# Transformer trunk: convolution mixer, gated feed-forward layers and decayed causal attention

A Trainium2 kernel in Tile, and a series of changes to it. Each change is traced through the code, then its result is given.

The activations stay transposed as eight [128, 512] tiles, and, the small `wf` product aside, each fp32 product with a dense weight is made of three FP32r matmuls over `hi` and `lo` halves. In the dense stages a `Line` lists the weight units: a `One` gives one output tile through 48 matmuls, and a `Seven` gives two output tiles through seven half-size products, with sums formed on GpSimd and VectorE. `Line.use` traces loads into `raw` and splits into `w` ahead of the matmuls, `operands` builds the moving side from `sum` tiles, and results accumulate in the `mm` and `st` PSUM banks. Attention runs between the dense stages with other pools and interleaves projection matmuls with scores, softmax and value products. Tile derives waits from tile accesses and slots, while `in_order`, `ordered` and `tc.issue_after` only add scheduling edges.

## The inputs

The reference program's inputs, by name, type and shape:

~~~text
x: float32 [1, 512, 1024]
attn_norm: float32 [2, 1024]
ffn_norm: float32 [2, 1024]
a_w_in: float32 [1, 1024, 3072]
a_conv: float32 [1, 3, 1024]
a_w_out: float32 [1, 1024, 1024]
kv_norm: float32 [1024]
w_kvf: float32 [1024, 2064]
b_f: float32 [16]
k_norm: float32 [64]
b_w_qg: float32 [1, 1024, 2048]
q_norm: float32 [1, 64]
b_w_out: float32 [1, 1024, 1024]
ffn_w_up: float32 [2, 1024, 5632]
ffn_conv: float32 [2, 3, 2816]
ffn_w_down: float32 [2, 2816, 1024]
~~~

## The kernel

This version passes the check below.

~~~python
from contextlib import ExitStack, contextmanager
import concourse.bass as bass
import concourse.tile as tile
from concourse import mybir
from concourse._compat import with_exitstack
F32 = mybir.dt.float32
F32R = mybir.dt.float32r
BF16 = mybir.dt.bfloat16
AF = mybir.ActivationFunctionType
ALU = mybir.AluOpType
PSUM = bass.MemoryType.PSUM
DRAM = bass.MemoryType.DRAM
P = 128
T = 512
D = 1024
KT = D // P
HT = T // 2
H = 16
NP = H // 2
HD = 64
DFF = 2816
JT = DFF // P
NB = T // P
EPS = 1e-6
PG = {"mix": 0, "ffn0": 8, "kv": 16, "attn": 24, "ffn1": 32}
PC_A = 40
PC_F = (64, 64 + 66)
PC_QN = 196
PC_KN = 197
PC_BF = 198
NPAR = 208
C_ID = 0
C_MASK = 128
C_E = 256
C_ET = 384
NCST = 384 + 1024
@with_exitstack
def trunk(ctx: ExitStack, tc: tile.TileContext, x_t, a_in, a_out, up0, down0, wk, wv, wf, wqg, b_out,
          up1, down1, par, cst, out_t):
    nc = tc.nc
    const = ctx.enter_context(tc.tile_pool(name="const", bufs=1))
    misc = ctx.enter_context(tc.tile_pool(name="misc", bufs=8))
    small = ctx.enter_context(tc.tile_pool(name="small", bufs=3))
    normed_ = ctx.enter_context(tc.tile_pool(name="norm", bufs=16))
    banks = {n: ctx.enter_context(tc.tile_pool(name=n, bufs=b, space=PSUM))
             for n, b in (("mm", 2), ("st", 4), ("at", 2))}
    dram = ctx.enter_context(tc.tile_pool(name="dram", bufs=1, space=DRAM))
    pool = {}
    def stage(*sizes):
        pools = ExitStack()
        pool.clear()
        for name, bufs in sizes:
            pool[name] = pools.enter_context(tc.tile_pool(name=name, bufs=bufs))
        return pools
    count = [0]
    def new(pool, tag, shape, dtype, **kw):
        count[0] += 1
        return pool.tile(shape, dtype, tag=tag, name=f"{tag}_{count[0]}", **kw)
    def G(dtype=F32):
        return new(pool["g"], "g", [P, T], dtype)
    def M(dtype=F32):
        return new(misc, "m", [P, T], dtype)
    def N():
        return new(normed_, "n", [P, T], F32R)
    def W(dtype=F32):
        return new(pool["w"], "w", [P, 2 * T], dtype)
    def R():
        return new(pool["raw"], "raw", [P, 2 * T], F32)
    def S():
        return new(pool["sum"], "sum", [P, 2 * T], F32)
    turn = [0]
    def bank(name):
        return new(banks[name], name, [P, T], F32)
    def mmps():
        turn[0] += 1
        return bank(("mm", "mm", "st", "st", "st", "st")[turn[0] % 6])
    pr = const.tile([P, NPAR], F32, tag="pr", name="pr")
    cs = const.tile([P, C_ET], F32, tag="cs", name="cs")
    dense = (("raw", 4), ("sum", 3), ("g", 32), ("w", 13))
    pools = stage(*dense)
    x = [G() for _ in range(KT)]
    ones = const.tile([P, P], F32R, tag="ones", name="ones")
    nc.vector.memset(ones.bitcast(F32), 1.0)
    busy = G(F32R)
    nc.vector.memset(busy.bitcast(F32), 0.0)
    idle = bank("at")
    one1 = const.tile([P, 16], F32, tag="one1", name="one1")
    nc.vector.memset(one1, 1.0)
    ident = cs[:, C_ID:C_ID + P]
    def parts(raw, n):
        step = 2 * T if "w" in pool else T
        for c0 in range(0, n, step):
            c1 = min(n, c0 + step)
            if step > T:
                hi, lo = W(F32R), W(F32R)
            else:
                hi, lo = new(pool["whi"], "whi", [P, T], F32R), new(pool["wlo"], "wlo", [P, T], F32R)
            w = c1 - c0
            nc.scalar.copy(out=hi[:, :w], in_=raw[:, c0:c1])
            nc.vector.tensor_tensor(out=lo[:, :w], in0=raw[:, c0:c1], in1=hi[:, :w].bitcast(F32), op=ALU.subtract)
            yield from ((hi[:, c:c + P], lo[:, c:c + P]) for c in range(0, w, P))
    def weights(src):
        raw = R()
        nc.sync.dma_start(out=raw, in_=src)
        yield from parts(raw, D)
    def mac(ps, lh, rh, first, last):
        for h in range(2):
            f = slice(h * T // 2, (h + 1) * T // 2)
            go, end = first and h == 0, last and h == 1
            nc.tensor.matmul(ps[:, f], lhsT=lh[0], rhs=rh[0][:, f], start=go, stop=False, skip_group_check=True)
            nc.tensor.matmul(ps[:, f], lhsT=lh[0], rhs=rh[1][:, f], start=False, stop=False, skip_group_check=True)
            nc.tensor.matmul(ps[:, f], lhsT=lh[1], rhs=rh[0][:, f], start=False, stop=end, skip_group_check=True)
    class Line:
        def __init__(self, ahead, loads):
            self.units, self.loaded, self.ready = [], 0, 0
            self.cap, self.rawcap = ahead, loads
        def add(self, unit):
            unit.line, unit.at = self, len(self.units)
            self.units.append(unit)
            return unit
        def use(self, unit):
            need, k = 0, unit.at
            while k < len(self.units):
                need += self.units[k].size
                if need > self.cap and k > unit.at:
                    break
                k += 1
            need, n = 0, max(k, self.ready)
            while n < len(self.units):
                need += self.units[n].raws
                if need > self.rawcap:
                    break
                n += 1
            while self.loaded < n:
                self.units[self.loaded].load()
                self.loaded += 1
            while self.ready < k:
                self.units[self.ready].prepare()
                self.ready += 1
    class One:
        size, raws = 2, 1
        def __init__(self, src):
            self.src = src
        def load(self):
            self.raw = R()
            nc.sync.dma_start(out=self.raw, in_=self.src)
        def prepare(self):
            self.w = list(parts(self.raw, D))
    def gemm(unit, xs):
        unit.line.use(unit)
        ps = mmps()
        for k, w in enumerate(unit.w):
            mac(ps, w, xs[k], k == 0, k == KT - 1)
        return ps
    def gemm2(units, xs, hold=1):
        units[1].line.use(units[1])
        pss = [mmps() for _ in units]
        for ks in (range(KT - hold), range(KT - hold, KT)):
            for unit, ps in zip(units, pss):
                for k in ks:
                    mac(ps, unit.w[k], xs[k], k == 0, k == KT - 1)
        return pss
    def split(src, hi=None, lo=None, eng=None):
        hi = hi if hi is not None else G(F32R)
        lo = lo if lo is not None else G(F32R)
        nc.scalar.copy(out=hi, in_=src)
        (eng or nc.vector).tensor_tensor(out=lo, in0=src, in1=hi.bitcast(F32), op=ALU.subtract)
        return hi, lo
    def scaled_split(src, gain, at=None):
        hi, lo = at or (G(F32R), G(F32R))
        chain["split"] = nc.scalar.activation(out=hi, in_=src, func=AF.Copy, scale=gain)
        chain["low"] = nc.vector.scalar_tensor_tensor(out=lo, in0=src, scalar=gain, in1=hi.bitcast(F32),
                                                      op0=ALU.mult, op1=ALU.subtract)
        return hi, lo
    chain = {}
    def ordered(ins, to):
        if to is not None:
            tc.add_manual_dep(ins.ins, to.ins.name,
                              mybir.DependencyInfo(mybir.DependencyClass.NoSync, mybir.DependencyReason.DATA),
                              reason="table set")
        return ins
    @contextmanager
    def in_order(*engines):
        traced = nc.cur_bb.bb.instructions
        n = len(traced)
        yield
        for eng in engines:
            own = [i for i in list(traced)[n:] if i.engine == eng.engine]
            for a, b in zip(own[:-1], own[1:]):
                tc.add_manual_dep(b, a.name, mybir.DependencyInfo(mybir.DependencyClass.NoSync,
                                                                  mybir.DependencyReason.DATA), reason="in order")
    def use_exp_ln():
        ins = nc.scalar.preload_act_table_set("natural_log_exp_and_others")
        chain["set"] = ordered(ins, chain.get("silu"))
    def act_el(**kw):
        chain["exp"] = ordered(nc.scalar.activation(**kw), chain["set"])
    def act_silu(**kw):
        chain["silu"] = ordered(nc.scalar.activation(**kw), chain.get("exp"))
    def rsqrt(out, v, n, tmp):
        a, b = tmp
        act_el(out=a[:n], in_=v[:n], func=AF.Ln)
        act_el(out=a[:n], in_=a[:n], func=AF.Exp, scale=-0.5)
        nc.scalar.activation(out=b[:n], in_=a[:n], func=AF.Square)
        nc.vector.scalar_tensor_tensor(out=b[:n], in0=v[:n], scalar=-0.5, in1=b[:n], op0=ALU.mult, op1=ALU.mult)
        nc.vector.scalar_tensor_tensor(out=out[:n], in0=b[:n], scalar=1.5, in1=a[:n], op0=ALU.add, op1=ALU.mult)
    class Norm:
        def __init__(self, gain):
            self.gain = PG[gain]
            self.acc = None
            self.xs = []
        def add(self, k):
            self.split(k)
            self.square(k)
        def split(self, k):
            g = self.gain + k
            self.xs.append(scaled_split(x[k], pr[:, g:g + 1], (N(), N())))
        def square(self, k, eng=None):
            sq = M()
            nc.scalar.activation(out=sq, in_=x[k], func=AF.Square)
            if self.acc is not None:
                (eng or nc.gpsimd).tensor_tensor(out=sq, in0=sq, in1=self.acc, op=ALU.add)
            self.acc = sq
        def finish(self):
            ps = bank("at")
            hi, lo = split(self.acc, M(F32R), M(F32R))
            nc.tensor.matmul(ps, lhsT=ones, rhs=hi, start=True, stop=False)
            nc.tensor.matmul(ps, lhsT=ones, rhs=lo, start=False, stop=True)
            v = new(const, "v1", [P, T], F32, bufs=1)
            r = new(const, "r", [P, T], F32, bufs=1)
            nc.vector.tensor_scalar(out=v, in0=ps, scalar1=1.0 / D, scalar2=EPS, op0=ALU.mult, op1=ALU.add)
            rsqrt(r, v, P, (M(), M()))
            return r, v
    def blocks(t, n=HT):
        return t.rearrange("p (a c) -> p a c", c=n)
    def operands(f):
        t, v = S(), blocks(f)
        tv = blocks(t)
        nc.vector.tensor_tensor(out=tv[:, 0:2], in0=v[:, 0:4:3], in1=v[:, 1:2].to_broadcast([P, 2, HT]),
                                op=ALU.subtract)
        nc.vector.tensor_tensor(out=tv[:, 2], in0=tv[:, 1], in1=v[:, 0], op=ALU.add)
        nc.vector.tensor_tensor(out=tv[:, 3], in0=tv[:, 2], in1=v[:, 2], op=ALU.subtract)
        ops = {}
        for names, src in (("57", tv[:, 0:2]), ("13", v[:, 0:4:3]), ("64", tv[:, 2:4])):
            hi, lo = G(F32R), G(F32R)
            nc.scalar.copy(out=blocks(hi), in_=src)
            nc.vector.tensor_tensor(out=blocks(lo), in0=src, in1=blocks(hi).bitcast(F32), op=ALU.subtract)
            for h, n in enumerate(names):
                ops[n] = hi[:, h * HT:(h + 1) * HT], lo[:, h * HT:(h + 1) * HT]
        g = G(F32R)
        nc.scalar.copy(out=g[:, 0:HT], in_=v[:, 2])
        nc.vector.tensor_tensor(out=g[:, HT:T], in0=v[:, 2], in1=g[:, 0:HT].bitcast(F32), op=ALU.subtract)
        ops["2"] = g[:, 0:HT], g[:, HT:T]
        return ops
    class Seven:
        size, raws = 7, 2
        def __init__(self, src, n):
            self.n, self.src = n, src
            self.b = n * P
        def load(self):
            b = self.b
            self.raw = R(), R()
            for h, r in enumerate(self.raw):
                nc.sync.dma_start(out=r[:, 0:2 * b], in_=self.src[:, 2 * h * b:2 * (h + 1) * b])
        def prepare(self):
            b, (r0, r1) = self.b, self.raw
            s, s2 = S(), S()
            nc.gpsimd.tensor_tensor(out=blocks(s[:, 0:2 * b], b), in0=blocks(r0[:, 0:2 * b], b),
                                    in1=blocks(r1[:, b:2 * b], b).to_broadcast([P, 2, b]), op=ALU.add)
            nc.gpsimd.tensor_tensor(out=s2[:, 0:b], in0=s[:, 0:b], in1=r0[:, b:2 * b], op=ALU.add)
            nc.gpsimd.tensor_tensor(out=s2[:, b:2 * b], in0=s2[:, 0:b], in1=r1[:, 0:b], op=ALU.add)
            self.w = {}
            for names, raw in (("75", s), ("14", r0), ("63", s2), ("2", r1)):
                n = len(names) * b
                hi = W(F32R)
                lo = hi[:, n:2 * n] if len(names) == 1 else W(F32R)
                nc.scalar.copy(out=hi[:, 0:n], in_=raw[:, 0:n])
                nc.vector.tensor_tensor(out=lo[:, 0:n], in0=raw[:, 0:n], in1=hi[:, 0:n].bitcast(F32), op=ALU.subtract)
                for h, m in enumerate(names):
                    self.w[m] = hi[:, h * b:(h + 1) * b], lo[:, h * b:(h + 1) * b]
        def go(self, names, xs, ks):
            l, r = slice(0, HT), slice(HT, T)
            for m in names:
                ps = {"1": self.b0[:, l], "2": self.b0[:, l], "5": self.b0[:, r], "3": self.b0[:, r],
                      "7": self.b1[:, l], "4": self.b1[:, l], "6": self.b1[:, r]}[m]
                for p in ks:
                    c = slice(p * P, (p + 1) * P)
                    wh, wl = (z[:, c] for z in self.w[m])
                    xh, xl = xs[p][m]
                    nc.tensor.matmul(ps, lhsT=wh, rhs=xh, start=m in "57" and p == 0, stop=False, skip_group_check=True)
                    nc.tensor.matmul(ps, lhsT=wh, rhs=xl, start=False, stop=False, skip_group_check=True)
                    nc.tensor.matmul(ps, lhsT=wl, rhs=xh, start=False, stop=p == self.n - 1, skip_group_check=True)
        def early(self, xs, ks):
            if 0 in ks:
                self.b0, self.b1 = mmps(), mmps()
                self.s = M()
                self.v = M()
            last = self.n - 1 in ks
            for m in "5761":
                self.go(m, xs, ks)
                if last and m == "5":
                    nc.scalar.copy(out=self.s[:, 0:HT], in_=self.b0[:, HT:T])
                if last and m == "7":
                    nc.scalar.copy(out=self.s[:, HT:T], in_=self.b1[:, 0:HT])
                    nc.gpsimd.tensor_tensor(out=self.s[:, 0:HT], in0=self.s[:, 0:HT], in1=self.s[:, HT:T], op=ALU.add)
            if last:
                nc.scalar.copy(out=self.v[:, HT:T], in_=self.b0[:, 0:HT])
                nc.vector.tensor_tensor(out=self.v[:, 0:HT], in0=self.v[:, HT:T], in1=self.b1[:, HT:T], op=ALU.subtract)
                nc.gpsimd.tensor_tensor(out=self.v[:, HT:T], in0=self.s[:, 0:HT], in1=self.v[:, 0:HT], op=ALU.add)
        def late(self, xs):
            self.go("342", xs, range(self.n))
    def added(sv, old, new_):
        l, r = slice(0, HT), slice(HT, T)
        (o0, o1), (x0, x1) = old, new_
        nc.gpsimd.tensor_tensor(out=o0[:, r], in0=o0[:, r], in1=sv.v[:, l], op=ALU.add)
        nc.vector.tensor_tensor(out=x1, in0=o1, in1=sv.v, op=ALU.subtract)
        nc.vector.tensor_tensor(out=x1[:, l], in0=x1[:, l], in1=sv.b1[:, l], op=ALU.subtract)
        return o0
    def conv(src, col):
        y = M()
        nc.scalar.activation(out=y, in_=src, func=AF.Copy, scale=pr[:, col + 2:col + 3])
        nc.vector.scalar_tensor_tensor(out=y[:, 1:T], in0=src[:, 0:T - 1], scalar=pr[:, col + 1:col + 2],
                                       in1=y[:, 1:T], op0=ALU.mult, op1=ALU.add)
        nc.vector.scalar_tensor_tensor(out=y[:, 2:T], in0=src[:, 0:T - 2], scalar=pr[:, col:col + 1],
                                       in1=y[:, 2:T], op0=ALU.mult, op1=ALU.add)
        return y
    def back(m, src=None):
        t = new(misc, "ld", [P, T], F32, bufs=3)
        nc.sync.dma_start(out=t, in_=(src or xsp)[m])
        return t
    def project(src, hs, norm, pss):
        for m in range(KT):
            if m < len(pss):
                ps = pss[m]
            else:
                ps = gemm(src[m], hs)
            old = back(m)
            x[m] = G()
            nc.vector.tensor_tensor(out=x[m], in0=ps, in1=old, op=ALU.add)
            if norm is not None:
                norm.add(m)
            nc.sync.dma_start(out=xsp[m], in_=x[m])
    class Project:
        def __init__(self, line, src, n):
            self.n = n
            self.sevens = [line.add(Seven(z, n)) for z in src]
        def run(self, xs, norm, last=False, hold=False, old=None):
            n, sevens = self.n, self.sevens
            if hold:
                for sv in sevens[:2]:
                    sv.line.use(sv)
                    sv.early(xs, range(n - 1))
                for sv in sevens[:2]:
                    sv.early(xs, (n - 1,))
            for q, sv in enumerate(sevens):
                if not hold or q > 1:
                    sv.line.use(sv)
                    sv.early(xs, range(n))
                sv.late(xs)
                self.end(q, sv, norm, last, old)
        def end(self, q, sv, norm, last, src):
            l, r = slice(0, HT), slice(HT, T)
            m0, m1 = 2 * q, 2 * q + 1
            old = [back(m, src) for m in (m0, m1)]
            for m in (m0, m1):
                x[m] = G()
            o0 = added(sv, old, (x[m0], x[m1]))
            if last:
                nc.scalar.dma_start(out=out_t[m1], in_=x[m1])
            if last and q == KT // 2 - 1:
                for f, eng in ((r, nc.scalar), (l, nc.sync)):
                    nc.vector.tensor_tensor(out=x[m0][:, f], in0=sv.b0[:, f], in1=o0[:, f], op=ALU.add)
                    eng.dma_start(out=out_t[m0][:, f], in_=x[m0][:, f])
            else:
                nc.vector.tensor_tensor(out=x[m0], in0=sv.b0, in1=o0, op=ALU.add)
                if last:
                    nc.sync.dma_start(out=out_t[m0], in_=x[m0])
            for m in (m0, m1):
                if norm is not None:
                    norm.add(m)
                if not last:
                    nc.sync.dma_start(out=xsp[m], in_=x[m])
    def half(f, k):
        return f[:, (k % 2) * T:(k % 2 + 1) * T]
    def mixer(line, norm, nxt, first):
        tiles_ = {}
        for i, c in [(1, 0), (1, 1), (1, 2)] + [(i, c) for i in range(2, KT) for c in range(3)]:
            tiles_[i, c] = line.add(One(a_in[i, c]))
        out = Project(line, a_out, KT // 2)
        seq = ffn_line(line, up0, down0)
        bu = []
        for i in range(KT):
            ph, pc, pb = first if i == 0 else (None, None, None)
            if i == 1:
                ph = early
            elif i:
                ph = gemm(tiles_[i, 0], norm.xs)
            if i == 0:
                early = gemm(tiles_[1, 0], norm.xs)
                r, _ = norm.finish()
                r2 = M()
                nc.scalar.activation(out=r2, in_=r, func=AF.Square)
            hr = M()
            nc.vector.tensor_tensor(out=hr, in0=ph, in1=r2, op=ALU.mult)
            if pc is None:
                pc = gemm(tiles_[i, 1], norm.xs)
            ch = M()
            nc.vector.tensor_tensor(out=ch, in0=pc, in1=hr, op=ALU.mult)
            u = conv(ch, PC_A + 3 * i)
            nc.gpsimd.tensor_tensor(out=u, in0=u, in1=r, op=ALU.mult)
            if pb is None:
                pb = gemm(tiles_[i, 2], norm.xs)
            if i % 2 == 0:
                f = S()
            nc.vector.tensor_tensor(out=half(f, i), in0=pb, in1=u, op=ALU.mult)
            if i % 2:
                bu.append(operands(f))
        out.run(bu, nxt, hold=True, old=x_t)
        return seq
    def ffn_line(line, up, down):
        seq, k0 = [], 0
        for j in range(JT):
            seq.append(("up", j, [line.add(One(up[j, c])) for c in range(2)]))
            if j in (6, 14, JT - 1):
                n = (j + 1) // 2 - k0
                seq.append(("down", j, Project(line, [z[:, 4 * k0 * P:4 * (k0 + n) * P] for z in down], n)))
                k0 += n
        return seq
    def ffn(seq, col, norm, nxt, last=False):
        r = None
        us, late = [], None
        for kind, j, w in seq:
            if kind == "down":
                if j < JT - 1:
                    w.run(us, None)
                    us = []
                    late()
                else:
                    late()
                    w.run(us, nxt, last=last, hold=True)
                continue
            if late:
                late()
            if j == 0:
                pa, pg = gemm2(w, norm.xs)
                r, _ = norm.finish()
            else:
                pa = gemm(w[0], norm.xs)
            a = M()
            nc.vector.tensor_tensor(out=a, in0=pa, in1=r, op=ALU.mult)
            y = conv(a, col + 3 * j)
            act_silu(out=y, in_=y, func=AF.Silu)
            if j > 0:
                pg = gemm(w[1], norm.xs)
            g = M()
            nc.vector.tensor_tensor(out=g, in0=pg, in1=r, op=ALU.mult)
            if j % 2 == 0:
                f = S()
            def late(g=g, y=y, j=j, f=f):
                nc.gpsimd.tensor_tensor(out=half(f, j), in0=g, in1=y, op=ALU.mult)
                if j % 2:
                    us.append(operands(f))
    def attention(norm, nxt_norm):
        xkv = norm.xs
        use_exp_ln()
        csp = dram.tile([H, T], F32, tag="csp", name="csp")
        et0 = G(F32R)
        et1 = G(F32R)
        etf = [M(), M()]
        E = const.tile([P, P], F32R, tag="E", name="E")
        identb = const.tile([P, P], BF16, tag="identb", name="identb")
        maskb = const.tile([P, P], BF16, tag="maskb", name="maskb")
        nc.vector.tensor_copy(out=E, in_=cs[:, C_E:C_E + P])
        nc.vector.tensor_copy(out=identb, in_=ident)
        nc.vector.tensor_copy(out=maskb, in_=cs[:, C_MASK:C_MASK + P])
        for q, (a, b) in enumerate(zip(etf, (et0, et1))):
            nc.sync.dma_start(out=a, in_=cst[:, C_ET + q * T:C_ET + (q + 1) * T])
            nc.vector.tensor_copy(out=b, in_=a)
        def ET(t):
            return (et0, et1)[t // 4][:, (t % 4) * P:(t % 4 + 1) * P]
        qg = const.tile([P, 16], F32, tag="qg", name="qg")[:, 0:1]
        nc.vector.tensor_scalar_mul(out=qg, in0=pr[:, PC_QN:PC_QN + 1], scalar1=HD ** -0.5)
        kg = pr[:, PC_KN:PC_KN + 1]
        wfr = M()
        nc.sync.dma_start(out=wfr[:, 0:KT * H], in_=wf)
        whl = G(F32R)[:, 0:KT * 48].rearrange("p (k c) -> p k c", c=48)
        nc.vector.memset(whl.bitcast(F32), 0.0)
        wfv = wfr[:, 0:KT * H].rearrange("p (k h) -> p k h", h=H)
        nc.vector.tensor_copy(out=whl[:, :, 0:H], in_=wfv)
        nc.vector.tensor_tensor(out=whl[:, :, 32:48], in0=wfv, in1=whl[:, :, 0:H].bitcast(F32), op=ALU.subtract)
        vs = [[] for _ in range(NB)]
        r = rt = None
        for half in range(2):
            pv = [bank(n) for n in (("mm", "mm", "st", "st"), ("st", "st", "mm", "mm"))[half]]
            for u in range(4):
                raw = R()
                nc.sync.dma_start(out=raw, in_=wv[half, u])
                w = []
                for c in (0, T):
                    hi = new(pool["whi"], "whi", [P, T], F32R)
                    lo = new(pool["wlo"], "wlo", [P, T], F32R)
                    nc.scalar.copy(out=hi, in_=raw[:, c:c + T])
                    nc.vector.tensor_tensor(out=lo, in0=raw[:, c:c + T], in1=hi.bitcast(F32), op=ALU.subtract)
                    w.append((hi, lo))
                def step(t, k2):
                    k = 2 * u + k2
                    q = slice(t * P, (t + 1) * P)
                    mac(pv[t], (xkv[k][0][:, q], xkv[k][1][:, q]), w[k2], k == 0, k == KT - 1)
                if u < 3:
                    for k2 in range(2):
                        for t in range(NB):
                            step(t, k2)
                    if half == 0 and u == 1:
                        r, v1 = norm.finish()
                    if half == 0 and u == 2:
                        rt = const.tile([P, 16], F32, tag="rt", name="rt")[:, 0:NB]
                        tp = bank("st")
                        for i in range(NB):
                            nc.tensor.transpose(out=tp[:, i * H:(i + 1) * H], in_=r[:H, i * P:(i + 1) * P],
                                                identity=ident[:H, :H])
                        nc.vector.tensor_copy(out=rt, in_=tp[:, 0:NB * H].rearrange("p (i h) -> p i h", h=H)[:, :, 0])
                else:
                    for t in range(NB):
                        for k2 in range(2):
                            step(t, k2)
            for t in range(NB):
                for e in range(2):
                    v = G(F32R)
                    vs[t].append(v)
                    v = v.rearrange("p (c s d) -> p c s d", s=2, d=HD)
                    src = pv[t][:, e * 256:e * 256 + 256].rearrange("p (c d) -> p c d", d=HD)
                    nc.scalar.activation(out=v[:, :, e], in_=src, func=AF.Copy, scale=rt[:, t:t + 1])
                    nc.vector.scalar_tensor_tensor(out=v[:, :, 1 - e], in0=src, scalar=rt[:, t:t + 1],
                                                   in1=v[:, :, e].bitcast(F32), op0=ALU.mult, op1=ALU.subtract)
        pf = bank("at")
        for k in range(KT):
            nc.tensor.matmul(pf[:48], lhsT=whl[:, k, :], rhs=xkv[k][0], start=k == 0, stop=False)
            nc.tensor.matmul(pf[:48], lhsT=whl[:, k, :], rhs=xkv[k][1], start=False, stop=k == KT - 1)
        z, a, b = M(), M(), M()
        nc.scalar.copy(out=z[:H], in_=pf[32:48])
        nc.vector.tensor_tensor(out=z[:H], in0=pf[:H], in1=z[:H], op=ALU.add)
        nc.vector.tensor_tensor(out=z[:H], in0=z[:H], in1=r[:H], op=ALU.mult)
        nc.vector.tensor_scalar_add(out=z[:H], in0=z[:H], scalar1=pr[:H, PC_BF:PC_BF + 1])
        nc.scalar.activation(out=a[:H], in_=z[:H], func=AF.Abs)
        act_el(out=a[:H], in_=a[:H], func=AF.Exp, scale=-1.0)
        nc.vector.tensor_scalar_add(out=b[:H], in0=a[:H], scalar1=1.0)
        nc.vector.tensor_scalar(out=z[:H], in0=z[:H], scalar1=-1.0, scalar2=0.0, op0=ALU.mult, op1=ALU.max)
        c = M()
        nc.vector.tensor_scalar_add(out=c[:H], in0=b[:H], scalar1=-1.0)
        nc.vector.tensor_tensor(out=a[:H], in0=a[:H], in1=c[:H], op=ALU.subtract)
        act_el(out=b[:H], in_=b[:H], func=AF.Ln)
        act_el(out=c[:H], in_=b[:H], func=AF.Exp, scale=-1.0)
        nc.vector.tensor_tensor(out=a[:H], in0=a[:H], in1=c[:H], op=ALU.mult)
        nc.vector.tensor_tensor(out=a[:H], in0=a[:H], in1=b[:H], op=ALU.add)
        nc.vector.tensor_tensor(out=z[:H], in0=z[:H], in1=a[:H], op=ALU.add)
        cc = M()
        nc.vector.tensor_tensor_scan(out=cc[:H], data0=z[:H], data1=z[:H], initial=0.0,
                                     op0=ALU.add, op1=ALU.bypass)
        nc.sync.dma_start(out=csp, in_=cc[:H])
        cq = const.tile([P, NB, H], F32, tag="cq", name="cq")
        def own_decay():
            tp = bank("st")
            for i in range(NB):
                nc.tensor.transpose(out=tp[:, i * H:(i + 1) * H], in_=cc[:H, i * P:(i + 1) * P],
                                    identity=ident[:H, :H])
            nc.vector.tensor_scalar_mul(out=cq.rearrange("p i h -> p (i h)"), in0=tp[:, 0:NB * H], scalar1=-1.0)
        waiting, jobs = [], []
        def later(n, fn):
            waiting.append([n, fn])
        def tick():
            for w in list(waiting):
                w[0] -= 1
                if w[0] <= 0:
                    waiting.remove(w)
                    w[1]()
        class Job:
            def __init__(self, src, xs, done, ks=None):
                self.src, self.xs, self.done = src, xs, done
                self.w, self.ps, self.k = None, None, 0
            def load(self):
                if self.w is None:
                    self.w = list(weights(self.src))
        def fill(n):
            while n > 0:
                able = [j for j in jobs[:2] if j.k < len(j.xs)]
                if able:
                    j = able[0]
                    if j.k == 0:
                        j.load()
                        j.ps = bank("mm")
                        if len(jobs) > 1 and j is jobs[0]:
                            jobs[1].load()
                    mac(j.ps, j.w[j.k], j.xs[j.k], j.k == 0, j.k == KT - 1)
                    j.k += 1
                    if j.k == KT:
                        jobs.remove(j)
                        j.done(j.ps)
                n -= 1
                tick()
        later(19, own_decay)
        ev = G()[:H]
        nc.vector.tensor_scalar_mul(out=ev, in0=v1[:H], scalar1=EPS)
        def raw_head(ps, at=None):
            raw = at or G()
            nc.scalar.copy(out=raw, in_=ps)
            sq = M()
            nc.scalar.activation(out=sq, in_=ps, func=AF.Square)
            return raw, split(sq, M(F32R), M(F32R), nc.gpsimd)
        def sums(pss, m, sq, first, last):
            nc.tensor.matmul(pss[:H], lhsT=E[:, m * H:(m + 1) * H], rhs=sq[0], start=first, stop=False)
            nc.tensor.matmul(pss[:H], lhsT=E[:, m * H:(m + 1) * H], rhs=sq[1], start=False, stop=last)
        ys = []
        for _ in range(3):
            yy = G(F32R)
            nc.vector.memset(yy.bitcast(F32), 0.0)
            ys.append(yy)
        def roots(pss, yy):
            v, a = M(), M()
            nc.vector.scalar_tensor_tensor(out=v[:H], in0=pss[:H], scalar=1.0 / HD, in1=ev, op0=ALU.mult, op1=ALU.add)
            y = M()
            rsqrt(y, v, H, (a, M()))
            nc.vector.tensor_copy(out=yy[:H], in_=y[:H])
            nc.vector.tensor_tensor(out=yy[32:48], in0=y[:H], in1=yy[:H].bitcast(F32), op=ALU.subtract)
        def normed(raw, yy, t, gain, eng=None):
            ps = bank("st")
            nc.tensor.matmul(ps, lhsT=ET(t), rhs=yy, start=True, stop=True)
            k = M()
            nc.vector.scalar_tensor_tensor(out=k, in0=raw, scalar=gain, in1=ps, op0=ALU.mult, op1=ALU.mult)
            return split(k, eng=eng or nc.gpsimd)
        kraw, qraw, qsq, sgs = {}, {}, {}, {}
        pss = bank("at")
        def k_done(m):
            def fn(ps):
                kraw[m], sq = raw_head(ps)
                def follow():
                    sums(pss, m, sq, m == 0, m == NP - 1)
                    if m == NP - 1:
                        roots(pss, ys[2])
                later(9, follow)
            return fn
        def q_done(t):
            def fn(ps):
                qraw[t], qsq[t] = raw_head(ps, N().bitcast(F32))
            return fn
        def q_norm(u):
            q = bank("st")
            for t in (2 * u, 2 * u + 1):
                sums(q, t, qsq[t], t % 2 == 0, t % 2 == 1)
            roots(q, ys[u % 2])
        def g_done(t):
            def fn(ps):
                sg = G()
                nc.vector.tensor_tensor(out=sg, in0=ps, in1=r, op=ALU.mult)
                act_el(out=sg, in_=sg, func=AF.Exp, scale=-1.0)
                act_el(out=sg, in_=sg, func=AF.Ln, bias=one1[:, 0:1], scale=1.0)
                act_el(out=sg, in_=sg, func=AF.Exp, scale=-1.0)
                sgs[t] = sg
            return fn
        xq = []
        for m in range(NP):
            jobs.append(Job(wk[m], xkv, k_done(m)))
        queue = [("q", t) for t in range(4)]
        for t in range(NP):
            queue.append(("g", t))
            if t + 4 < NP:
                queue.append(("q", t + 4))
        for kind, t in queue:
            jobs.append(Job(wqg["qg".index(kind), t], xq, (q_done if kind == "q" else g_done)(t)))
        for m in range(NP):
            fill(KT)
            xq.append(scaled_split(back(m), pr[:, PG["attn"] + m:PG["attn"] + m + 1], (N(), N()) if m > 2 else None))
        rows = (slice(0, HD), slice(HD, P))
        og = []
        class Pair:
            def __init__(self, t):
                self.t = t
                self.sA = [new(pool["s"], "s", [P, T], F32) for _ in range(2)]
                self.sB = [new(pool["s"], "s", [P, T], F32) for _ in range(2)]
                self.sC = new(pool["s"], "s", [P, T], F32)
                self.mx, self.bb, self.sm = (new(small, tag, [P, 4, NB], F32)[:, 0:2] for tag in ("mx", "bb", "sm"))
            def at(self, e, i):
                if i == 3:
                    return self.sA[e]
                if i == 2:
                    return self.sB[e][:, 0:384]
                if i == 0:
                    return self.sB[e][:, 384:512]
                return self.sC[:, 256 * e:256 * e + 256]
            def decay(self, q, k):
                self.q, self.k = q, k
                self.nck = []
                for e in range(2):
                    n = new(misc, "ld", [P, T], F32, bufs=3)
                    nc.sync.dma_start(out=n, in_=csp[2 * self.t + e].partition_broadcast(P))
                    self.nck.append(n)
            def scores(self, i):
                (qh, ql), (kh, kl) = self.q, self.k
                w = (i + 1) * P
                q = slice(i * P, w)
                pss = [bank("st"), bank("st")]
                for n, (lt, rt_) in enumerate(((qh, kh), (qh, kl), (ql, kh))):
                    for e in range(2):
                        nc.tensor.matmul(pss[e][:, 0:w], lhsT=lt[rows[e], q], rhs=rt_[rows[e], 0:w],
                                         start=n == 0, stop=False)
                for e in range(2):
                    nc.tensor.matmul(pss[e][:, q], lhsT=identb, rhs=maskb, start=False, stop=True)
                    nc.vector.tensor_tensor_reduce(out=self.at(e, i), in0=pss[e][:, 0:w], in1=self.nck[e][:, 0:w],
                                                   op0=ALU.add, op1=ALU.max, scale=1.0, scalar=-3.0e38,
                                                   accum_out=self.mx[:, e, i:i + 1])
            def softmax(self, i):
                cqt = cq[:, i, 2 * self.t:2 * self.t + 2]
                mx, bb, sm = (z[:, :, i] for z in (self.mx, self.bb, self.sm))
                nc.vector.tensor_tensor(out=mx, in0=mx, in1=cqt, op=ALU.add)
                nc.vector.tensor_tensor(out=bb, in0=cqt, in1=mx, op=ALU.subtract)
                for e in range(2):
                    s = self.at(e, i)
                    act_el(out=s, in_=s, func=AF.Exp, bias=bb[:, e:e + 1], scale=1.0, accum_out=sm[:, e:e + 1])
                nc.vector.reciprocal(out=sm, in_=sm)
                for e in range(2):
                    s = self.at(e, i)
                    nc.gpsimd.tensor_scalar(out=s, in0=s, scalar1=sm[:, e:e + 1], scalar2=1.0,
                                            op0=ALU.mult, op1=ALU.mult)
            def transposed(self, cols):
                ps = bank("st")
                for e, j, c0 in cols:
                    for i in range(j, NB):
                        d = c0 + (i - j) * P
                        nc.tensor.transpose(out=ps[:, d:d + P], in_=self.at(e, i)[:, j * P:(j + 1) * P],
                                            identity=ident)
                return split(ps, new(pool["pt"], "pt", [P, T], F32R), new(pool["pt"], "pt", [P, T], F32R))
            def pv(self, e, j, c0, hl, first=False, last=False):
                n = T - j * P
                half, c = divmod(self.t, 4)
                v = vs[j][2 * half + e][:, c * P:c * P + P]
                for q in range(2):
                    nc.tensor.matmul(self.po[e][:, j * P:T], lhsT=v, rhs=hl[q][:, c0:c0 + n],
                                     start=first and q == 0, stop=last and q == 1)
            def gate(self):
                o = M()
                for e in range(2):
                    nc.scalar.copy(out=o[rows[e]], in_=self.po[e][rows[1 - e]])
                for e in range(2):
                    nc.vector.tensor_tensor(out=o[rows[e]], in0=self.po[e][rows[e]], in1=o[rows[e]], op=ALU.add)
                nc.gpsimd.tensor_tensor(out=o, in0=o, in1=sgs[self.t], op=ALU.mult)
                gated = split(o, eng=nc.gpsimd if self.t < NP - 2 else nc.vector)
                if self.t < NP - 1:
                    later(1, lambda: og.append(gated))
                else:
                    ends.append(gated)
        kept, ends = [], []
        for m in range(2):
            jobs.append(Job(b_out[m], og, kept.append))
        def need(d, t):
            while t not in d:
                fill(1)
            return d[t]
        need(qraw, 1)
        fill(5)
        q_norm(0)
        fill(5)
        k_ = normed(kraw[0], ys[2], 0, kg)
        fill(4)
        q_ = normed(qraw[0], ys[0], 0, qg[:, 0:1])
        fill(3)
        cur = None
        for t in range(NP + 1):
            more = t + 1 < NP
            prev, cur = cur, Pair(t) if t < NP else None
            if prev:
                prev.po = [bank("at"), bank("at")]
            if cur:
                cur.decay(q_, k_)
                cur.scores(0)
            if more and t % 2 == 1:
                need(qraw, t + 2)
                q_norm((t + 1) // 2)
            if prev:
                a0 = prev.transposed([(0, 0, 0)])
            fill(1)
            if cur:
                cur.scores(1)
            if prev:
                a1 = prev.transposed([(0, 1, 0), (0, 3, 384)])
                prev.pv(0, 0, 0, a0, first=True)
            if cur:
                cur.softmax(1)
                cur.scores(2)
            if prev:
                b0 = prev.transposed([(1, 0, 0)])
            if cur:
                cur.softmax(2)
            if prev:
                c2 = prev.transposed([(0, 2, 0), (1, 2, 256)])
                prev.pv(0, 1, 0, a1)
                prev.pv(0, 3, 384, a1)
                b1 = prev.transposed([(1, 1, 0), (1, 3, 384)])
            fill(2)
            if cur:
                cur.softmax(0)
                cur.scores(3)
                cur.softmax(3)
            fill(2)
            if prev:
                prev.pv(1, 0, 0, b0, first=True)
            fill(1)
            if more:
                q_ = normed(qraw[t + 1], ys[(t + 1) // 2 % 2], t + 1, qg[:, 0:1], nc.vector)
                k_ = normed(kraw[t + 1], ys[2], t + 1, kg)
            fill(1)
            if prev:
                prev.pv(0, 2, 0, c2, last=True)
                prev.pv(1, 2, 256, c2)
            fill(1)
            if prev:
                prev.pv(1, 1, 0, b1)
                prev.pv(1, 3, 384, b1, last=True)
            fill(6)
            if prev:
                need(sgs, t - 1)
                prev.gate()
        fill(2 * KT)
        w2 = list(weights(b_out[2]))
        ps2 = bank("st")
        for k in range(KT - 1):
            mac(ps2, w2[k], og[k], k == 0, False)
        og.append(ends[0])
        fill(2)
        mac(ps2, w2[KT - 1], og[KT - 1], False, True)
        kept.append(ps2)
        line = Line(8, 2)
        project([line.add(One(z)) if m >= len(kept) else None for m, z in enumerate(b_out)], og, nxt_norm, kept)
    use_exp_ln()
    xsp = dram.tile([KT, P, T], F32, tag="xsp", name="xsp")
    for _ in range(9):
        nc.tensor.matmul(idle, lhsT=ones, rhs=busy, start=True, stop=True)
    n1 = Norm("mix")
    first = [mmps() for _ in range(3)]
    raws = [[G() for _ in range(2)] for _ in range(3)]
    def load_x(k):
        nc.sync.dma_start(out=x[k], in_=x_t[k])
    def load_w(i, c):
        nc.sync.dma_start(out=raws[i][c], in_=a_in[0, i][:, c * T:(c + 1) * T])
    nc.sync.dma_start(out=pr, in_=par)
    load_x(0)
    for i in range(3):
        load_w(i, 0)
    load_x(1)
    load_x(2)
    for i in range(3):
        load_w(i, 1)
    for k in range(3, KT):
        load_x(k)
    nc.gpsimd.dma_start(out=cs, in_=cst[:, 0:C_ET])
    ws = [[], [], []]
    def split_w(i):
        rw = raws[i][len(ws[i]) // 4]
        hi, lo = split(rw)
        ws[i].extend((hi[:, c:c + P], lo[:, c:c + P]) for c in range(0, T, P))
    with in_order(nc.scalar, nc.vector):
        for k in range(KT):
            n1.split(k)
            for i in range(3):
                if k in (0, 2):
                    split_w(i)
                mac(first[i], ws[i][k], n1.xs[k], k == 0, k == KT - 1)
    n2 = Norm("ffn0")
    line = Line(15, 4)
    with tc.issue_after(chain["split"].ins), tc.issue_after(chain["low"].ins):
        for k in range(KT):
            n1.square(k, nc.vector)
            x[k] = None
        seq = mixer(line, n1, n2, first)
    n3 = Norm("kv")
    ffn(seq, PC_F[0], n2, n3)
    pools.close()
    n4 = Norm("ffn1")
    with stage(("raw", 3), ("whi", 4), ("wlo", 4), ("g", 42), ("pt", 6), ("s", 10)):
        attention(n3, n4)
    with stage(*dense):
        ffn(ffn_line(Line(15, 4), up1, down1), PC_F[1], n4, None, last=True)
def kernel(**inputs):
    import numpy as np
    import concourse.bacc as _bacc
    from concourse.bass_utils import run_bass_kernel_spmd as _run
    f = np.float32
    inp = {k: np.asarray(v) for k, v in inputs.items()}
    def tiles(w):
        k, m = w.shape
        return w.reshape(k // P, P, m // P, P).transpose(2, 1, 0, 3).reshape(m // P, P, k)
    def pairs(w, cuts):
        t = tiles(w)
        t = t.reshape(t.shape[0] // 2, 2, P, -1, 2, P)
        a = [t[:, i, :, c0:c1, e].reshape(t.shape[0], P, -1)
             for c0, c1 in zip(cuts[:-1], cuts[1:]) for i, e in ((0, 0), (1, 1), (0, 1), (1, 0))]
        return np.concatenate(a, axis=2)
    def columns(v):
        return v.reshape(-1, P).T
    arrays = {}
    arrays["x_t"] = inp["x"][0].T.reshape(KT, P, T)
    w = tiles(inp["a_w_in"][0]).reshape(3, KT, P, D)
    arrays["a_in"] = np.stack([w[2], w[1], w[0]], axis=1)
    arrays["a_out"] = pairs(inp["a_w_out"][0], (0, KT // 2))
    for l in range(2):
        u = tiles(inp["ffn_w_up"][l]).reshape(2, JT, P, D)
        arrays[f"up{l}"] = np.stack([u[0], u[1]], axis=1)
        arrays[f"down{l}"] = pairs(inp["ffn_w_down"][l], (0, 3, 7, JT // 2))
    wkvf = inp["w_kvf"]
    arrays["wk"] = tiles(wkvf[:, :D])
    arrays["wv"] = (wkvf[:, D:2 * D].reshape(4, 2, P, 2, 4, 2, HD).transpose(3, 0, 2, 1, 5, 4, 6)
                    .reshape(2, 4, P, 2 * T))
    arrays["wf"] = wkvf[:, 2 * D:].reshape(KT, P, H).transpose(1, 0, 2).reshape(P, KT * H)
    arrays["wqg"] = tiles(inp["b_w_qg"][0]).reshape(2, NP, P, D)
    arrays["b_out"] = tiles(inp["b_w_out"][0])
    par = np.zeros((P, NPAR), f)
    for name, v in (("mix", inp["attn_norm"][0]), ("ffn0", inp["ffn_norm"][0]), ("kv", inp["kv_norm"]),
                    ("attn", inp["attn_norm"][1]), ("ffn1", inp["ffn_norm"][1])):
        par[:, PG[name]:PG[name] + KT] = columns(v)
    par[:, PC_A:PC_A + 24] = inp["a_conv"][0].reshape(3, KT, P).transpose(2, 1, 0).reshape(P, 24)
    for l in range(2):
        par[:, PC_F[l]:PC_F[l] + 66] = inp["ffn_conv"][l].reshape(3, JT, P).transpose(2, 1, 0).reshape(P, 66)
    par[:, PC_QN] = np.concatenate([inp["q_norm"][0]] * 2)
    par[:, PC_KN] = np.concatenate([inp["k_norm"]] * 2)
    par[:H, PC_BF] = inp["b_f"]
    arrays["par"] = par
    cst = np.zeros((P, NCST), f)
    cst[:, C_ID:C_ID + P] = np.eye(P)
    cst[:, C_MASK:C_MASK + P] = np.triu(np.ones((P, P)), 1) * -1.0e30
    for t in range(NP):
        for e in range(2):
            cst[64 * e:64 * e + 64, C_E + t * H + 2 * t + e] = 1.0
            for row in (0, 32):
                cst[row + 2 * t + e, C_ET + t * P + 64 * e:C_ET + t * P + 64 * e + 64] = 1.0
    arrays["cst"] = cst
    arrays = {k: np.ascontiguousarray(v) for k, v in arrays.items()}
    nc = _bacc.Bacc("TRN2", target_bir_lowering=False, num_devices=1)
    order = ["x_t", "a_in", "a_out", "up0", "down0", "wk", "wv", "wf", "wqg", "b_out", "up1", "down1", "par", "cst"]
    args = [nc.dram_tensor(k, arrays[k].shape, F32, kind="ExternalInput").ap() for k in order]
    args.append(nc.dram_tensor("out_t", (KT, P, T), F32, kind="ExternalOutput").ap())
    with tile.TileContext(nc) as tc:
        trunk(tc, *args)
    r = _run(nc, [arrays], core_ids=[0])
    got = np.asarray(r.results[0]["out_t"])
    return np.ascontiguousarray(got.reshape(D, T).T)[None]
~~~

## The check

Each version is built for the chip and then run in the instruction-level simulator with its race detector on. The run must end, and the outputs must be finite and agree with the reference within bounds. A version can fail by a data race (a PSUM bank conflict among them), a semaphore race, a deadlock, NaN or inf, wrong values, a read of memory that it has not written, or a refusal by the build. The simulator fills memory that was never written with NaN and refuses most reads of bytes that still belong to an earlier tile. Tile gives a tile its slot at its first write; tiles of one tag take their slots in the order in which the code first writes them, while other ready work may be reordered; a deadlock over slots is found when the kernel is built.

## Change 1, to the kernel above

~~~diff
--- before.py
+++ after.py
@@ -271,8 +271,7 @@
             self.w = {}
             for names, raw in (("75", s), ("14", r0), ("63", s2), ("2", r1)):
                 n = len(names) * b
-                hi = W(F32R)
-                lo = hi[:, n:2 * n] if len(names) == 1 else W(F32R)
+                hi, lo = W(F32R), raw.bitcast(F32R)
                 nc.scalar.copy(out=hi[:, 0:n], in_=raw[:, 0:n])
                 nc.vector.tensor_tensor(out=lo[:, 0:n], in0=raw[:, 0:n], in1=hi[:, 0:n].bitcast(F32), op=ALU.subtract)
                 for h, m in enumerate(names):
~~~

The change makes `Seven.prepare` write each low half over its source, `s`, `r0`, `s2` or `r1`, instead of into `W` tiles. Two things are to be checked: whether the three `sum` slots suffice when `s` and `s2` live until the matmuls of `early` and `late` while `operands` also takes slots, and whether the four `raw` slots suffice when `r0` and `r1` live as long.

In `mixer`, `use` for `tiles_[6, 2]` counts four `One` units and one `Seven`, 8 + 7 = 15, so the first `Seven` of `out` is prepared there. Its `s` and `s2` take two `sum` slots, and `f` of i = 6 takes the third. Since `lo` for "75" is now `s` and for "63" is `s2`, both live until their matmuls have run for all four `p`. The last, `xs[3]`, comes from `operands(f)` at i = 7, which first writes a fourth tile, `t`, from `f`. `t` waits for a slot, `f` waits to be read into `t`, and `s` and `s2` wait for `xs[3]`, which needs `t`. Three slots are held in a circle: a deadlock.

On `raw`, the first two units hold four slots, and the third unit's load waits for the first unit's `late`, behind the same circle. The diff also makes `r0` and `r1`, which DMAs fill as plain fp32, operands of FP32r matmuls, which the back end's verifier refuses. Tile allocates slots on leaving `TileContext`, before the back end sees any instruction, so the deadlock is met first.

Verdict: it deadlocks.

Result: the version deadlocked.

~~~text
DeadlockException: Deadlock detected!
Tile ld_255_1986 (needed by I-1987, InstDMACopy from kernel.py::327) is waiting for a slot of tag 'ld' of pool 'misc' (bufs=3); all of that tag's slots are held by ld_244_1923, ld_245_1925, ld_254_1984.
Tile raw_196_1481 (needed by I-1483, InstDMACopy from kernel.py::263) is waiting for a slot of tag 'raw' of pool 'raw' (bufs=4); all of that tag's slots are held by raw_167_1178, raw_168_1179, raw_178_1297, raw_179_1298.
Tile sum_212_1710 (needed by I-1711, InstTensorTensor from kernel.py::238) is waiting for a slot of tag 'sum' of pool 'sum' (bufs=3); all of that tag's slots are held by sum_198_1485, sum_199_1486, sum_205_1551.
If the tiles on a line above must be live at the same time, raise bufs= for their tag or give some of them another tag.
  line 937, in kernel: with tile.TileContext(nc) as tc:
~~~

## Change 2, to the kernel above

~~~diff
--- before.py
+++ after.py
@@ -1,4 +1,4 @@
-from contextlib import ExitStack, contextmanager
+from contextlib import ExitStack
 import concourse.bass as bass
 import concourse.tile as tile
 from concourse import mybir
@@ -76,7 +76,7 @@
         return bank(("mm", "mm", "st", "st", "st", "st")[turn[0] % 6])
     pr = const.tile([P, NPAR], F32, tag="pr", name="pr")
     cs = const.tile([P, C_ET], F32, tag="cs", name="cs")
-    dense = (("raw", 4), ("sum", 3), ("g", 32), ("w", 13))
+    dense = (("raw", 4), ("sum", 4), ("g", 32), ("w", 12))
     pools = stage(*dense)
     x = [G() for _ in range(KT)]
     ones = const.tile([P, P], F32R, tag="ones", name="ones")
@@ -179,16 +179,6 @@
                               mybir.DependencyInfo(mybir.DependencyClass.NoSync, mybir.DependencyReason.DATA),
                               reason="table set")
         return ins
-    @contextmanager
-    def in_order(*engines):
-        traced = nc.cur_bb.bb.instructions
-        n = len(traced)
-        yield
-        for eng in engines:
-            own = [i for i in list(traced)[n:] if i.engine == eng.engine]
-            for a, b in zip(own[:-1], own[1:]):
-                tc.add_manual_dep(b, a.name, mybir.DependencyInfo(mybir.DependencyClass.NoSync,
-                                                                  mybir.DependencyReason.DATA), reason="in order")
     def use_exp_ln():
         ins = nc.scalar.preload_act_table_set("natural_log_exp_and_others")
         chain["set"] = ordered(ins, chain.get("silu"))
@@ -855,15 +845,14 @@
         rw = raws[i][len(ws[i]) // 4]
         hi, lo = split(rw)
         ws[i].extend((hi[:, c:c + P], lo[:, c:c + P]) for c in range(0, T, P))
-    with in_order(nc.scalar, nc.vector):
-        for k in range(KT):
-            n1.split(k)
-            for i in range(3):
-                if k in (0, 2):
-                    split_w(i)
-                mac(first[i], ws[i][k], n1.xs[k], k == 0, k == KT - 1)
+    for k in range(KT):
+        n1.split(k)
+        for i in range(3):
+            if k in (0, 2):
+                split_w(i)
+            mac(first[i], ws[i][k], n1.xs[k], k == 0, k == KT - 1)
     n2 = Norm("ffn0")
-    line = Line(15, 4)
+    line = Line(14, 4)
     with tc.issue_after(chain["split"].ins), tc.issue_after(chain["low"].ins):
         for k in range(KT):
             n1.square(k, nc.vector)
@@ -876,7 +865,7 @@
     with stage(("raw", 3), ("whi", 4), ("wlo", 4), ("g", 42), ("pt", 6), ("s", 10)):
         attention(n3, n4)
     with stage(*dense):
-        ffn(ffn_line(Line(15, 4), up1, down1), PC_F[1], n4, None, last=True)
+        ffn(ffn_line(Line(14, 4), up1, down1), PC_F[1], n4, None, last=True)
 def kernel(**inputs):
     import numpy as np
     import concourse.bacc as _bacc
~~~

The change removes `in_order` from the opening splits, moves one slot from `w` to `sum`, and lowers the dense lines' cap to 14. Two things are to be checked: whether twelve `w` slots let both held `Seven` units of `Project.run` finish `early` before the first `late`, and whether the opening scalar and vector work stays correct with only its data and slot dependencies.

In `run` with `hold`, the first `use` counts two units, 7 + 7 = 14, the new cap, and prepares the second; the first was prepared among the last `One` units. Twelve `w` slots take the first unit's seven tiles and five of the second's: "75", "14" and `hi` of "63". Two tiles wait, `lo` of "63" and the tile of "2". The first unit's "75" pair is read only by products 5 and 7, both in `early`. Those matmuls need `xs`, traced before `run`, and nothing of the second unit, so they may go ahead of its waiting product 6. They free the two missing slots without any `late`. In the last `operands`, `sum` holds at most `f`, `s`, `s2` and `t`, four of four.

In the opening, `split` and `scaled_split` each read `hi` as `in1`, so the vector instruction follows the scalar one, and `mac` reads both tiles. Tile tracks these accesses and the loads. Slots never bind: `norm` needs 16 of 16, and `g` needs 8 + 1 + 6 + 12 = 27 of 32. The removed edges were NoSync order and carried no data.

Verdict: it passes the check.

Result: the version passed the check.

## Change 3, to the kernel above

~~~diff
--- before.py
+++ after.py
@@ -863,7 +863,7 @@
                     split_w(i)
                 mac(first[i], ws[i][k], n1.xs[k], k == 0, k == KT - 1)
     n2 = Norm("ffn0")
-    line = Line(15, 4)
+    line = Line(8, 6)
     with tc.issue_after(chain["split"].ins), tc.issue_after(chain["low"].ins):
         for k in range(KT):
             n1.square(k, nc.vector)
@@ -876,7 +876,7 @@
     with stage(("raw", 3), ("whi", 4), ("wlo", 4), ("g", 42), ("pt", 6), ("s", 10)):
         attention(n3, n4)
     with stage(*dense):
-        ffn(ffn_line(Line(15, 4), up1, down1), PC_F[1], n4, None, last=True)
+        ffn(ffn_line(Line(8, 6), up1, down1), PC_F[1], n4, None, last=True)
 def kernel(**inputs):
     import numpy as np
     import concourse.bacc as _bacc
~~~

The change gives both dense lines a prepare cap of 8 and a load cap of 6, leaving the pools alone. Two things are to be checked: whether loads traced up to six raws ahead can each get one of the four `raw` slots through a `prepare` that can run, and whether `gemm2` and the `hold` path of `Project.run` still find every unit prepared before use.

`use` starts its load count at `max(k, self.ready)` and traces up to six raws beyond it, while every unit before `k` is prepared in the same call. `raw` slots go out in unit order, so a fifth or sixth load waits behind earlier units and holds nothing. An earlier unit's raw is freed by its own `prepare`. That needs `w` tiles: four `One` units take 8 of 13 and a `Seven` takes 7, and slots come back from matmuls of units still earlier, which need no later load.

The break requires `k > unit.at`, so the unit in use is always below `k`, and `self.ready` steps through every unit before it. `gemm2` calls `use` on `units[1]`, which therefore prepares `units[0]` too. For `hold`, 2 + 7 = 9 and 7 + 7 = 14 both exceed 8, so each `Seven` is prepared at its own `use`, after every `operands`, whose `sum` tiles are therefore taken before its own. Seven tiles of the first and "75", "14", "63" of the second make 13, all that `early` reads. The second's "2" takes a slot that the first's "75" frees in `early`.

Verdict: it passes the check.

Result: the version passed the check.

## Change 4, to the kernel above

~~~diff
--- before.py
+++ after.py
@@ -125,10 +125,10 @@
                 if need > self.cap and k > unit.at:
                     break
                 k += 1
-            need, n = 0, max(k, self.ready)
+            need, n = 0, unit.at
             while n < len(self.units):
                 need += self.units[n].raws
-                if need > self.rawcap:
+                if need > self.rawcap and n >= k:
                     break
                 n += 1
             while self.loaded < n:
@@ -138,7 +138,7 @@
                 self.units[self.ready].prepare()
                 self.ready += 1
     class One:
-        size, raws = 2, 1
+        size, raws = 1, 1
         def __init__(self, src):
             self.src = src
         def load(self):
~~~

The change counts loads in `Line.use` from `unit.at`, always loading up to `k`, and declares `One` as size 1 while it still takes two `W` tiles. Two things are to be checked: whether the thirteen `w` slots are freed by matmuls that can run with that many units prepared ahead, and whether a `Seven` waiting for `w` leaves enough `sum` slots for `operands`.

At `tiles_[5, 1]`, `use` counts eight `One` units and the first `Seven`, 8 + 7 = 15, which ask for 16 + 7 = 23 `W` tiles of thirteen slots. Slots go out in unit order. Each `One` frees its pair through its own 48 matmuls on `norm.xs`, which wait for no later unit. The tiles for "75" are the 17th and 18th, so they are served once three `One` units, up to `tiles_[6, 0]`, are done.

On `sum`, `f` of i = 4, `s` and `s2` then hold three slots while `t` waits. Those three units' results go to `M` tiles and to `f`, which has its slot, so "75" is copied, `s` is freed and `t` proceeds. At `tiles_[7, 2]` the second `Seven` is prepared too, 1 + 7 + 7 = 15; a third would make 22. The first holds seven `w` slots, and the other six take "75", "14" and "63" of the second. That frees its `s` and `s2`, and only "2" waits. The last `t` gets a slot and `xs[3]` follows. The last `up` unit of `ffn` gives the same sums.

Verdict: it passes the check.

Result: the version passed the check.
